# A change to a kernel

A Trainium2 kernel in raw Bass. Each change is traced through the code before it is run; then its result is given, and at the end why.

## The inputs

From the reference program:

~~~python
D_MODEL = 1024
BATCH = 1
SEQ = 512
DEPTH = 2
N_A = DEPTH // 2
N_B = DEPTH - N_A
D_FF = 2816
NORM_EPS = 1e-6
RW_HEAD_DIM = 64
RW_HEADS = D_MODEL // RW_HEAD_DIM
LORA_DECAY = 64
LORA_ICLR = 64
LORA_GATE = 160
RW_GN_EPS = 64e-5
NSA_HEADS = 16
NSA_GROUPS = 4
HEADS_PER_GROUP = NSA_HEADS // NSA_GROUPS
HEAD_DIM = D_MODEL // NSA_HEADS
L_CMP = 32
D_CMP = 16
L_SEL = 64
N_SEL = 16
WINDOW = 512
CMP_HIDDEN = 256
Q_BLK = 32
ROPE_THETA = 10000.0
FORCE_SCORE = 1e6
NEG_INF = -1e30
kernel_name = 'rwkv7_nsa_yoco_macaron'
~~~

The reference program's inputs, by name, type and shape:

~~~text
x: float32 [1, 512, 1024]
norm_ffn1: float32 [2, 1024]
ffn1_w_gate: float32 [2, 1024, 2816]
ffn1_w_up: float32 [2, 1024, 2816]
ffn1_w_down: float32 [2, 2816, 1024]
norm_mix: float32 [2, 1024]
norm_ffn2: float32 [2, 1024]
ffn2_w_gate: float32 [2, 1024, 2816]
ffn2_w_up: float32 [2, 1024, 2816]
ffn2_w_down: float32 [2, 2816, 1024]
rw_mu: float32 [1, 6, 1024]
rw_w_rkv: float32 [1, 3, 1024, 1024]
rw_w0: float32 [1, 1024]
rw_w_lora_a: float32 [1, 1024, 64]
rw_w_lora_b: float32 [1, 64, 1024]
rw_a0: float32 [1, 1024]
rw_a_lora_a: float32 [1, 1024, 64]
rw_a_lora_b: float32 [1, 64, 1024]
rw_g_lora_a: float32 [1, 1024, 160]
rw_g_lora_b: float32 [1, 160, 1024]
rw_k_k: float32 [1, 1024]
rw_k_a: float32 [1, 1024]
rw_r_k: float32 [1, 16, 64]
rw_gn_w: float32 [1, 1024]
rw_gn_b: float32 [1, 1024]
rw_w_o: float32 [1, 1024, 1024]
kv_norm: float32 [1024]
kv_w: float32 [1024, 1536]
kv_k_norm: float32 [3, 64]
cmp_pos_k: float32 [32, 64]
cmp_k_w1: float32 [2048, 256]
cmp_k_w2: float32 [256, 64]
cmp_pos_v: float32 [32, 64]
cmp_v_w1: float32 [2048, 256]
cmp_v_w2: float32 [256, 64]
nsa_w_q: float32 [1, 1024, 1072]
nsa_q_norm: float32 [1, 64]
nsa_w_o: float32 [1, 1024, 1024]
~~~

## The kernel

This version passes the check below. Parts that the changes do not touch are left out, as marked.

~~~python
from contextlib import ExitStack
import numpy as np
import concourse.bass as bass
from concourse import mybir
ALU = mybir.AluOpType
ACT = mybir.ActivationFunctionType
AX = mybir.AxisListType
F32 = mybir.dt.float32
F32R = mybir.dt.float32r
P = 128
T = 512
D = 1024
ND = D // P
F = 2816
NF = F // P
KMAX = 8
# ... lines 17 to 25 left out
        self.nc, self.ins, self.consts = nc, ins, consts
        sb = lambda name, shape, dt=F32: ctx.enter_context(nc.sbuf_tensor(name, shape, dt))
        self.x = sb("x_res", [P, ND, T])
        self.ones = sb("ones", [P, P])
        self.head_ones = sb("head_ones", [P, P])
        self.ident = sb("ident", [P, P])
        self.eps = sb("eps", [P, 2])
        self.row, n = {}, 0
# ... lines 34 to 49 left out
    core.whi = sb("w_hi", [P, SLOTS, KMAX, P], F32R)
    core.wlo = sb("w_lo", [P, SLOTS, KMAX, P], F32R)
def open_stage(core, ctx, tag, names):
    nc = core.nc
    s = {n: nc.alloc_semaphore(f"{n}_{tag}") for n in names}
    sb = lambda name, shape, dt=F32: ctx.enter_context(nc.sbuf_tensor(f"{name}_{tag}", shape, dt))
    ps = lambda name, shape: ctx.enter_context(nc.psum_tensor(f"{name}_{tag}", shape, F32))
# ... lines 57 to 70 left out
def done(unit):
    return unit + (SLOTS + 1)
# ... lines 73 to 78 left out
def load_unit(sp, s, core, slot, count, source, cols=None):
# ... lines 80 to 82 left out
def split_unit(dve, s, core, slot, rounds, count, k, m=P, cols=None):
# ... lines 84 to 92 left out
    nc.vector.tensor_tensor(lo, raw, fp(hi), ALU.subtract).then_inc(s["w_ready"], 1)
def three_passes(core, out, slot, k, hi, lo, first, last):
    nc = core.nc
    whi, wlo = core.whi[:, slot, k], core.wlo[:, slot, k]
    nc.tensor.matmul(out, whi, hi, start=first, stop=False)
    nc.tensor.matmul(out, whi, lo, start=False, stop=False)
    return nc.tensor.matmul(out, wlo, hi, start=False, stop=last)
NORM_SEMS = ["h_hi", "h_lo", "ms_mm", "ms", "rstd", "sq_0", "sq_sum_0"]
def square_tiles(core, act, s, x_done=None, sq="sq", sq_sum="sq_sum"):
# ... lines 102 to 107 left out
def sum_squares(core, pool, s, sq="sq", sq_sum="sq_sum"):
# ... lines 109 to 112 left out
        before = core.sq_sum[:] if d else core.zero[:, 0:1].to_broadcast([P, T])
# ... lines 114 to 116 left out
    def __init__(self, core, s, sb, p_ms, gain, first=False):
        self.first = first
        self.core, self.s, self.gain, self.p_ms = core, s, gain, p_ms
# ... lines 120 to 124 left out
        core, s = self.core, self.s
        A = core.nc.scalar.activation
# ... lines 127 to 152 left out
def ffn(core, tag, x_gain, w_gate, w_up, w_down, ahead):
# ... lines 154 to 158 left out
    with ExitStack() as ctx:
        s, sb, ps = open_stage(core, ctx, tag, FFN_SEMS)
# ... lines 161 to 164 left out
        ahi = sb("ahi", [P, KMAX, T], F32R)
        alo = sb("alo", [P, KMAX, T], F32R)
        p_gate = ps("p_gate", [P, 2, T])
        p_up = ps("p_up", [P, 2, T])
        p_down = ps("p_down", [P, 2, T])
# ... lines 170 to 172 left out
        def _(sp):
            unit = 0
            for f0, nf in groups:
                skip = 1 if f0 == 0 else 0
                with sp.Fori(0, nf // 2 - skip) as i:
                    for j in range(4):
                        w = gate if j % 2 == 0 else up
                        src = w[:, :, bass.ds(2 * P * i + (f0 + 2 * skip + j // 2) * P, P)]
                        load_unit(sp, s, core, j, 4 * i + (unit + 4 * skip + j), src)
                unit += 2 * nf
                with sp.Fori(0, ND // 4) as i:
                    for j in range(4):
                        src = down[:, f0:f0 + nf, bass.ds(4 * P * i + j * P, P)]
# ... lines 186 to 191 left out
            dve.sem_inc(s["w_ready"], SLOTS)
            dve.sem_inc(s["gu_free"], 2)
            dve.sem_inc(s["x_done"], 2)
# ... lines 195 to 224 left out
        def _(pe):
            pe.sem_inc(s["w_free"], SLOTS)
            if not norm.first:
                norm.tensor(pe)
            unit, ftile, dtile = 0, 0, 0
            for f0, nf in groups:
# ... lines 231 to 243 left out
                if f0 == 0:
                    gate_up(0, True)
                    with pe.Fori(0, nf // 2 - 1) as i:
                        gate_up(i + 1, False)
                else:
                    with pe.Fori(0, nf // 2) as i:
# ... lines 250 to 265 stand in the diff
        def _(act):
            act.sem_inc(s["silu"], 1)
            norm.scalar(act)
            ftile = 0
            for f0, nf in groups:
# ... lines 271 to 280 left out
            square_tiles(core, act, s, ("x_done", 2 + (len(groups) - 1) * ND + 1))
# ... lines 282 to 284 left out
            pool.sem_inc(s["a_lo"], 1)
# ... lines 286 to 303 left out
MAIN = ("r", "k", "v")
MIX_SEMS = ["raw0", "raw1", "raw2", "raw3", "w_free", "w_hi", "w_ready", "rstd", "h", "ms_mm", "ms",
            "dx", "mix32", "mix_hi", "mix_lo", "out", "st0", "st1", "st2", "st3", "ready", "pad"]
def mix_project(core, tag, rkv, lora):
# ... lines 308 to 311 left out
    first, n = {}, 0
    for name, _, units in PASSES:
        first[name] = n
# ... lines 315 to 320 left out
    def cols(name, m):
        return slice(P - m, P) if name == "la" else slice(0, m)
    with ExitStack() as ctx:
        s, sb, ps = open_stage(core, ctx, tag, MIX_SEMS)
# ... lines 325 to 364 left out
            dve.sem_inc(s["w_ready"], SLOTS)
# ... lines 366 to 400 left out
        def _(act):
# ... lines 402 to 405 left out
            def round_tile(name, m, slot, d):
                act.wait_ge(s["mix32"], m + 1)
                act.wait_ge(s["ready"], 1)
                dst = mhi[:, buf[name], d] if isinstance(d, int) else flat(mhi[:, buf[name], one(d)])
# ... lines 410 to 412 left out
            for name, _, n in PASSES:
                def step(unit, slot, rounds, e, j):
# ... lines 415 to 418 left out
                    if name in MAIN:
# ... lines 420 to 424 left out
                        dst = rkv[MAIN.index(name)].rearrange("(e p) t -> e p t", p=P)[one(e)].rearrange("a p t -> p (a t)")
# ... lines 426 to 436 left out
        def _(pool):
# ... lines 438 to 440 left out
            def low_tile(name, m, slot, d):
                pool.wait_ge(s["mix_hi"], m + 5)
                pool.wait_ge(s["ready"], 1)
                if isinstance(d, int):
                    dst, hi = mlo[:, buf[name], d], fp(mhi[:, buf[name], d])
                else:
                    dst, hi = flat(mlo[:, buf[name], one(d)]), flat(fp(mhi[:, buf[name], one(d)]))
# ... lines 448 to 457 left out
        def _(pe):
            pe.sem_inc(s["w_free"], SLOTS)
            nc.tensor.matmul(p_ms[:], core.ones[:], core.sq_sum[:], start=True, stop=True).then_inc(s["ms_mm"], 1)
            for name, _, n in PASSES:
                if name in complete:
                    pe.wait_ge(s["mix_lo"], complete[name] + 4)
                def step(unit, slot, rounds, e, j):
# ... lines 465 to 471 left out
                    mm.then_inc(s["w_free"], 1)
                units_of(pe, name, step)
    close_stage(core, s)
PAIR_EVENTS = {
# ... lines 476 to 485 stand in the diff
NC_ = T // C
NT = T // P
KAPPA = float(np.exp(-0.5))
# ... lines 489 to 491 left out
def recurrence(core, tag, rkv, lora, yhi, ylo):
    nc, ins = core.nc, core.ins
    with ExitStack() as ctx:
        s, sb, ps = open_stage(core, ctx, tag, list(PAIR_EVENTS) + ["ready", "consts", "pv", "zeroed"])
        def at(eng, p, name, k):
            eng.wait_ge(s[name], p * PAIR_EVENTS[name] + k)
        def plain(eng):
            eng.sem_inc(s["ready"], 1)
        def steps(eng, prepare, step, finish):
# ... lines 501 to 503 left out
            with eng.Fori(0, ND // 2 - 1) as i:
                step(2 * i + 1, 1, False, False)
                step(2 * i + 2, 0, False, False)
            step(ND - 1, 1, False, True)
            for part in range(FINISH_PARTS):
# ... lines 509 to 517 stand in the diff
        pv = sb("pv", [P, ND, 8])
        cur = slots("cur", [P, 8])
        r, k, v = row("r"), row("k"), row("v")
# ... lines 521 to 527 left out
        sqk, kk0, kf, a1 = (row(n) for n in ("sqk", "kk0", "kf", "a1"))
        inv, kp = sqk, kf
        kk, beta = kk0, a1
        rk = core.sq_sum
# ... lines 532 to 558 stand in the diff
                if not first:
                    at(sp, p - 1, "bon", 1)
                    at(sp, p - 1, "tilde", 4)
                    at(sp, p - 1, "pk", 4)
                    at(sp, p - 1, "sqk", 1)
                for c, dst in enumerate((r, k, v)):
                    src = rkv[c].rearrange("(e p) t -> e p t", p=P)[one(p)].rearrange("a p t -> p (a t)")
# ... lines 566 to 570 left out
                cols = bass.ds(p * P, P)
# ... lines 572 to 582 left out
        def _(pe):
            def prepare(p, slot, part):
# ... lines 585 to 604 left out
                if part == 3:
                    at(pe, p, "rk", 1)
                    at(pe, p, "gsb", 1)
                    nc.tensor.matmul(bank[:, 5], core.head_ones[:], rk[:], start=True, stop=True).then_inc(s["bsum"], 1)
                if part >= 4:
# ... lines 610 to 624 stand in the diff
                    at(pe, p, "sqy", 1)
                    nc.tensor.matmul(bank[:, 6], core.head_ones[:], sqy[:], start=True, stop=True).then_inc(s["var"], 1)
# ... lines 627 to 675 stand in the diff
                    if not last and level < 4:
# ... lines 677 to 719 stand in the diff
                        at(pe, p, "z", 1)
                    else:
                        at(pe, p, "state", c - 1)
                    plain(pe)
                    for h in range(2):
                        hp = slice(C * h, C * h + C)
# ... lines 726 to 739 stand in the diff
                    for c in (2 * t, 2 * t + 1):
                        for h in range(2):
# ... lines 742 to 759 stand in the diff
        def _(act):
            A = nc.scalar.activation
            def prepare(p, slot, part):
# ... lines 763 to 778 left out
                if part == 2:
                    at(act, p, "ce", 1)
                    A(eex[:], ce[:], ACT.Exp, scale=-KAPPA).then_inc(s["eex"], 1)
                    A(ep[:], cc[:], ACT.Exp, scale=-KAPPA).then_inc(s["ep"], 1)
                    A(em[:], cc[:], ACT.Exp, scale=KAPPA).then_inc(s["em"], 1)
                    at(act, p, "qsum", 1)
                    A(q[slot][:], qs[:], ACT.Exp, scale=-KAPPA).then_inc(s["q"], 1)
                    at(act, p, "vturn", 1)
# ... lines 787 to 804 stand in the diff
                    at(act, p, "var", 1)
                    A(rs[:], bank[:, 6], ACT.Ln, scale=1.0 / C, bias=core.eps[:, 1:2]).then_inc(s["lny"], 1)
                    at(act, p, "lny", 1)
                    A(rs[:], rs[:], ACT.Exp, scale=-0.5).then_inc(s["rs"], 1)
                if part == 2:
                    at(act, p, "yn", 3)
                    plain(act)
                    A(flat(yhi[:, one(p)]), yn[:], ACT.Copy).then_inc(s["yhi"], 1)
            def step(p, slot, first, last):
# ... lines 814 to 818 left out
                for part in range(PARTS):
                    if part == 1 and not first:
                        finish(p - 1, 1 - slot, 2)
                    if part == 4:
                        for h in range(2):
                            at(act, p, "au_mm", h + 1)
                            A(au[h][:].rearrange("p t c -> p (t c)"), bank[:, 6 + h], ACT.Copy).then_inc(s["au"], 1)
                    if not last:
                        prepare(p + 1, 1 - slot, part)
            steps(act, prepare, step, finish)
        @block.gpsimd
# ... lines 830 to 836 stand in the diff
                    at(pool, p, "cur", 1)
                    at(pool, p, "loaded", 48)
                    plain(pool)
                    G.tensor_scalar(kk0[:], k[:], c[:, KK:KK + 1], None, ALU.mult).then_inc(s["pk"], 1)
# ... lines 841 to 845 left out
                    G.tensor_tensor(kp[:], k[:], kf[:], ALU.mult).then_inc(s["pk"], 1)
                if part == 1:
                    at(pool, p, "pk", 3)
                    at(pool, p, "inv", 1)
# ... lines 850 to 881 stand in the diff
                    if part == 0 and not first:
                        finish(p - 1, 1 - slot, 2)
            steps(pool, prepare, step, finish)
            pool.wait_ge(s["pair"], ND + 1)
        @block.vector
        def _(dve):
            V = nc.vector
            TT = V.tensor_tensor
# ... lines 890 to 896 left out
                V.tensor_scalar(pv[:, :, c], core.vec(name), a, None, ALU.mult)
            V.tensor_scalar(pv[:, :, OKA], core.vec("rw_k_a"), -0.5, 1.0, ALU.mult, ALU.add).then_inc(s["pv"], 1)
# ... lines 899 to 905 stand in the diff
                    plain(dve)
                    V.tensor_copy(c[:], pv[:, one(p)].rearrange("p a c -> p (a c)")).then_inc(s["cur"], 1)
# ... lines 908 to 933 left out
                    TT(ar[slot][:, :, 1], tiles(r[:]), tiles(ep[:]), ALU.mult).then_inc(s["tilde"], 1)
# ... lines 935 to 940 left out
            def finish(p, slot, part):
                c = cur[slot]
                if part == 0:
                    at(dve, p, "mean", 1)
                    V.scalar_tensor_tensor(out=dev[:], in0=bank[:, 6], scalar=-1.0 / C, in1=ysb[:], op0=ALU.mult,
                                           op1=ALU.add).then_inc(s["dev"], 1)
                if part == 2:
                    at(dve, p, "rs", 1)
                    V.scalar_tensor_tensor(out=yn[:], in0=dev[:], scalar=c[:, GNW:GNW + 1], in1=rs[:], op0=ALU.mult,
                                           op1=ALU.mult).then_inc(s["yn"], 1)
                    at(dve, p, "yn", 1)
                    V.scalar_tensor_tensor(out=yn[:], in0=yn[:], scalar=c[:, GNB:GNB + 1], in1=bon[slot][:], op0=ALU.add,
                                           op1=ALU.add).then_inc(s["yn"], 1)
                    at(dve, p, "yn", 2)
                    TT(yn[:], yn[:], gsb[slot][:], ALU.mult).then_inc(s["yn"], 1)
# ... lines 956 to 976 stand in the diff
                        prepare(p + 1, 1 - slot, level)
# ... lines 978 to 996 stand in the diff
                    V.scalar_tensor_tensor(out=st[:, c + 1], in0=bank[:, 4, c * C:(c + 1) * C], scalar=q[slot][:, c:c + 1],
                                           in1=zq[:, c], op0=ALU.mult, op1=ALU.add).then_inc(s["state"], 1)
            steps(dve, prepare, step, finish)
# ... lines 1000 to 1005 left out
        s, sb, ps = open_stage(core, ctx, tag, ADD_SEMS)
# ... lines 1007 to 1017 left out
            dve.sem_inc(s["w_ready"], SLOTS)
            dve.sem_inc(s["x_done"], 2)
# ... lines 1020 to 1023 left out
                nc.vector.tensor_tensor(core.x[:, u], core.x[:, u], p_out[:, u % 2], ALU.add).then_inc(s["x_done"], 1)
# ... lines 1025 to 1028 left out
            pe.sem_inc(s["w_free"], SLOTS)
# ... lines 1030 to 1038 left out
            square_tiles(core, act, s, ("x_done", 3))
# ... lines 1040 to 1043 left out
G = 4
KIND = G * C
N_CMP = (T - 32) // 16 + 1
CMP_LEN, CMP_STRIDE, CMP_HIDDEN = 32, 16, 256
# ... lines 1048 to 1054 left out
        self.core, self.s, self.w, self.units, self.gains, self.scale = core, s, weights.rearrange("(k p) e -> p k e", p=P), units, gains, scale
# ... lines 1056 to 1062 left out
        self.xt = sb("xt", [P, 4, T])
# ... lines 1064 to 1066 left out
        self.tok = sb("tok", [P, max(1, len(self.turned)), T])
# ... lines 1068 to 1074 left out
        return sum(len(unit[3]) for unit in self.units if unit[0] != "plain")
    def sync(self, sp):
        core, s = self.core, self.s
# ... lines 1078 to 1080 left out
        at = 0
# ... lines 1082 to 1089 left out
        core, s, V = self.core, self.s, self.core.nc.vector
        U = len(self.units)
        dve.sem_inc(s["w_ready"], SLOTS)
# ... lines 1093 to 1115 left out
                V.tensor_tensor(self.xt[0:m, u % 4], self.p_out[0:m, u % 4], self.norm.rstd[0:m], ALU.mult).then_inc(s["xt"], 1)
# ... lines 1117 to 1126 left out
        core, s, T_ = self.core, self.s, self.core.nc.tensor
        U = len(self.units)
        pe.sem_inc(s["w_free"], SLOTS)
# ... lines 1130 to 1167 left out
        core, s, A = self.core, self.s, self.core.nc.scalar.activation
# ... lines 1169 to 1202 left out
    def finish(self, act):
        act.wait_ge(self.s["early"], 16 * sum(unit[0] == "plain" for unit in self.units))
        act.wait_ge(self.s["stored"], 16 * self.stores())
# ... lines 1206 to 1218 left out
        s, sb, ps = open_stage(core, ctx, tag, HEADS_SEMS)
# ... lines 1220 to 1244 left out
        what, half = u * P // KIND, u % (KIND // P)
# ... lines 1246 to 1253 left out
        s, sb, ps = open_stage(core, ctx, "kv", HEADS_SEMS + [
            "tok", "pos", "w1", "w2", "blk", "h1", "gelu", "c2", "sqc", "c_ss", "c_ln", "c_rs", "pos_turned", "pos_copied",
            "kc", "vc", "cout", "c_gain"])
# ... lines 1257 to 1259 left out
        tok = [fp(t[:])[:, 0:G] for t in (heads.norm.hi, heads.norm.lo)]
# ... lines 1261 to 1360 left out
        for pair in range(2):
# ... lines 1362 to 1369 left out
STEPS = attention_steps()
# ... lines 1371 to 1378 left out
def attention(core, tag, q_plain, q_rot, gate_logits, k_rot, v_tok, k_cmp, v_cmp, yhi, ylo):
# ... lines 1380 to 1383 left out
    with ExitStack() as ctx:
        s, sb, ps = open_stage(core, ctx, tag, list(ATTENTION_EVENTS) + ["in0", "in1", "cmp_in0", "cmp_in1", "v_in0", "v_in1", "gl", "consts", "sig", "gt", "gates", "ready",
                                               "split", "rounded"])
        def at(eng, i, name, u):
            kinds = ATTENTION_EVENTS[name]
            whole, u = divmod(u, U)
            count = sum(st[0] in kinds for st in STEPS[:u + 1]) + whole * per_body[name]
            eng.wait_ge(s[name], i * per_body[name] + (per_body[name] + count))
# ... lines 1392 to 1415 left out
        bank = ps("bank", [P, 8, T])
# ... lines 1417 to 1588 left out
        def _(dve):
            V = nc.vector
# ... lines 1591 to 1677 left out
        s, sb, ps = open_stage(core, ctx, "setup", ["const", "rows", "x", "turned", "copied", "filled"])
        nt = T // P
        tok = sb("tok", [P, nt, D])
# ... lines 1681 to 1733 left out
def finish(core, out):
    nc = core.nc
    with ExitStack() as ctx:
        s, sb, ps = open_stage(core, ctx, "finish", ["turned", "copied", "out"])
        nt = T // P
        tok = sb("tok", [P, nt, D])
        turn = ps("turn", [P, 4, T])
        block = ctx.enter_context(nc.Block())
        steps = [(t, q) for t in range(nt) for q in range(2)]
        @block.tensor
        def _(pe):
            for n, (t, q) in enumerate(steps):
                if n >= 4:
                    pe.wait_ge(s["copied"], n - 3)
                for j in range(4):
                    mm = nc.tensor.transpose(turn[:, n % 4, j * P:(j + 1) * P],
                                             core.x[:, 4 * q + j, t * P:(t + 1) * P], core.ident[:])
                mm.then_inc(s["turned"], 1)
        @block.scalar
        def _(act):
            for n, (t, q) in enumerate(steps):
                act.wait_ge(s["turned"], n + 1)
                nc.scalar.activation(tok[:, t, q * T:(q + 1) * T], turn[:, n % 4], ACT.Copy).then_inc(s["copied"], 1)
        @block.sync
        def _(sp):
            dst = out.rearrange("b (t p) d -> t p (b d)", p=P)
            for t in range(nt):
                sp.wait_ge(s["copied"], 2 * t + 2)
                sp.dma_start(dst[t], tok[:, t]).then_inc(s["out"], 16)
            sp.wait_ge(s["out"], 16 * nt)
def program(nc, ins, consts, out):
    with ExitStack() as ctx:
        core = Core(nc, ctx, ins, consts)
# ... lines 1767 to 1773 left out
        with ExitStack() as mixing:
            hold = lambda name, shape, dt=F32: mixing.enter_context(nc.sbuf_tensor(name, shape, dt))
            lora = {n: hold(f"lora_{n}", [P, c, T]) for n, c in (("wa", 1), ("lg", 2))}
            mix_project(core, "mix", rkv, lora)
            yhi, ylo = hold("y_hi", [P, ND, T], F32R), hold("y_lo", [P, ND, T], F32R)
# ... lines 1779 to 1786 left out
        with ExitStack() as mixing:
            hold = lambda name, shape, dt=F32: mixing.enter_context(nc.sbuf_tensor(name, shape, dt))
# ... lines 1789 to 1791 left out
            yhi, ylo = hold("o_hi", [P, ND, T], F32R), hold("o_lo", [P, ND, T], F32R)
            attention(core, "att", q_plain, q_rot, gate_logits, shared["k_rot"], shared["v_tok"], shared["k_cmp"], shared["v_cmp"], yhi, ylo)
            project_add(core, "nwo", yhi, ylo, ins["nsa_w_o"][0], ffn_first_units(*weights(2, 1)))
        half_ffn(2, 1, [])
        finish(core, out)
# ... lines 1797 to 1809 stand in the diff
    rate = (10000.0 ** (-np.arange(half) / half)).astype(np.float32)
    angle = (np.arange(T, dtype=np.float32)[None, :] * rate[:, None]).astype(np.float64)
    t, n = np.arange(T).reshape(NT, P).T[:, :, None], np.arange(N_CMP)[None, None, :]
    tables["c_causal"] = np.where(b > a, -1e30, 0.0)
# ... lines 1814 to 1836 left out
~~~

## The check

Each version is built for the chip and then run in the instruction-level simulator with its race detector on. The run must end, and the outputs must be finite and agree with the reference within bounds. A version can fail by a data race, a semaphore race, a deadlock, NaN or inf, wrong values, a read of memory that it has not written, or a refusal by the build. The simulator fills memory that was never written with NaN and refuses most reads of bytes that still belong to an earlier tile. The race detector takes semaphore waits and drains, with what follows from them, as order. Queue order serves between TensorE's matmuls and transposes, except in the row-tile case below; on another engine it does not order a compute instruction's write after an earlier compute instruction's read, whatever the distance. It also counts as data races, when nothing orders them, two engines on one PSUM bank and 32-partition quadrant, reads included; two matmuls from different row tiles of one tiling mode into one bank and quadrant; and two Pool instructions in which different Q7 cores both read or both write the same 16 partitions, the cores being counted from each operand's start partition. A wait on an engine's compute instruction covers its earlier compute instructions. Most reads of SBUF or PSUM bytes last written under another tensor's name are refused, padding included.

## Change 1, to the kernel above

~~~diff
--- before.py
+++ after.py
@@ -250,16 +250,21 @@
                         gate_up(i, False)
                 unit += 2 * nf
                 ftile += nf
-                with pe.Fori(0, ND // 4) as i:
-                    for j in range(4):
-                        out = p_down[:, j % 2]
-                        pe.wait_ge(s["w_ready"], done(4 * i + (unit + j)))
-                        pe.wait_ge(s["x_done"], 4 * i + (dtile + j + 1))
-                        for k in range(nf):
-                            if j == 0:
-                                pe.wait_ge(s["a_lo"], f0 + k + 2)
-                            mm = three_passes(core, out, j, k, ahi[:, k], alo[:, k], k == 0, k == nf - 1)
-                        mm.then_inc(s["w_free"], 1)
+                for d in range(2):
+                    pe.wait_ge(s["w_ready"], done(unit + d))
+                    pe.wait_ge(s["x_done"], dtile + d + 1)
+                for k in range(nf):
+                    pe.wait_ge(s["a_lo"], f0 + k + 2)
+                    for d in range(2):
+                        mm = three_passes(core, p_down[:, d], d, k, ahi[:, k], alo[:, k], k == 0, k == nf - 1)
+                        if k == nf - 1:
+                            mm.then_inc(s["w_free"], 1)
+                for d in range(2, ND):
+                    pe.wait_ge(s["w_ready"], done(unit + d))
+                    pe.wait_ge(s["x_done"], dtile + d + 1)
+                    for k in range(nf):
+                        mm = three_passes(core, p_down[:, d % 2], d % 4, k, ahi[:, k], alo[:, k], k == 0, k == nf - 1)
+                    mm.then_inc(s["w_free"], 1)
                 unit += ND
                 dtile += ND
         @block.scalar
@@ -476,10 +481,10 @@
     "loaded": 16 * 3, "lora_w": 16 * 4, "cur": 1, "zp": 1, "ap": 1, "tw": 1, "ta": 1, "sqk": 1, "ssk": 1, "clip": 1, "lnk": 1,
     "inv": 1, "sg": 1, "cum": 1, "ctr": 1, "qsum": 1, "cc": 1, "ce": 1, "eex": 1, "ep": 1, "em": 1, "q": 1, "pk": 6,
     "tilde": 4, "rk": 1, "bsum": 1, "bon": 1, "gp": 1, "gsb": 1, "vturn": 1, "vtok": 1, "turn": 3, "tok": 3,
-    "score": 6, "bl": 4, "kl": 4, "nm": 2, "x_init": 6, "lakv": 1, "aw": 1, "g_mm": 10, "g": 10,
-    "x_mm": 10, "x": 10, "au_mm": 2, "au": 2, "rp_mm": 1, "rp": 1, "f_mm": 1, "f": 1, "z_mm": 1, "z": 1,
+    "score": 3, "bl": 2, "kl": 2, "nm": 2, "x_init": 6, "lakv": 1, "aw": 1, "g_mm": 10, "g": 10,
+    "x_mm": 10, "x": 10, "au_mm": 2, "au": 2, "rp_mm": 1, "rp": 1, "f_mm": 1, "f": 1, "z_mm": 1, "z": 1, "within": 1,
     "chain": 6, "state": 6, "y_mm": 1, "ysb": 1, "mean": 1, "dev": 1, "sqy": 1, "var": 1, "lny": 1, "rs": 1,
-    "yn": 3, "yhi": 1, "pair": 1, "pad": 4, "xv": 8, "spread": 4, "ublk": 2,
+    "yn": 3, "yhi": 1, "pair": 1,
 }
 PARTS, FINISH_PARTS = 7, 3
 C = 64
@@ -509,9 +514,9 @@
                 finish(ND - 1, 1, part)
         row = lambda name: sb(name, [P, T])
         slots = lambda name, shape: [sb(f"{name}{n}", shape) for n in range(2)]
-        masks = sb("masks", [P, 2, P])
-        merge = sb("merge", [P, 5, P])
-        first_level = sb("first", [P, 2, P])
+        masks = sb("masks", [P, 2, C])
+        merge = sb("merge", [P, 5, C])
+        first_level = sb("first", [P, 2, C])
         i64 = sb("i64", [P, C])
         resets = row("resets")
         half_log = sb("half_log", [P, 1])
@@ -532,27 +537,28 @@
         bon, gsb = slots("bon", [P, T]), slots("gsb", [P, T])
         ar = slots("ar", [P, NT, 2, P])
         bt, kt = row("bt"), row("kt")
-        bz = [sb(f"bz{h}", [P, T]) for h in range(2)]
-        kz = [sb(f"kz{h}", [P, T]) for h in range(2)]
         vtok, btok, ktok = (slots(n, [P, NT, P]) for n in ("vtok", "btok", "ktok"))
         aw = slots("aw", [P, NT, 2, P])
-        bl = [sb(f"bl{h}", [P, NT, 2, P]) for h in range(2)]
-        kl = [sb(f"kl{h}", [P, NT, 2, P]) for h in range(2)]
-        x = [sb(f"x{h}", [P, NT, P]) for h in range(2)]
-        xt = [sb(f"xt{h}", [P, NT, P]) for h in range(2)]
-        g = [sb(f"g{h}", [P, NT, P]) for h in range(2)]
-        au = g
+        bl = [sb(f"bl{h}", [P, NT, 2, C]) for h in range(2)]
+        kl = [sb(f"kl{h}", [P, NT, 2, C]) for h in range(2)]
+        xx = [sb(f"xx{h}", [P, 2, NT, C]) for h in range(2)]
+        x, xt = [t[:, 0] for t in xx], [t[:, 1] for t in xx]
+        g = [sb(f"g{h}", [P, NT, C]) for h in range(2)]
+        au = [sb(f"au{h}", [P, NT, P]) for h in range(2)]
         rp, ft, zq, st = row("rp"), sb("ft", [P, NC_, C]), sb("zq", [P, NC_, C]), sb("st", [P, NC_, C])
-        bblk, vblk, ublk = (sb(n, [P, NT, 2, 2, C]) for n in ("bblk", "vblk", "ublk"))
         ysb, rs = core.sq[:, 0], core.sq[:, 1]
         dev, sqy, yn = ysb, rs, ysb
         bank = ps("bank", [P, 8, T])
         block = ctx.enter_context(nc.Block())
         def tiles(view):
             return view.rearrange("p (t c) -> p t c", t=NT)
-        def by_chunks(view):
-            return view.rearrange("p t (a c) -> p t a c", a=1).to_broadcast([P, NT, 2, C])
-        chunks = core.head_ones[:].rearrange("p (o a c) -> p o a c", o=1, a=2).to_broadcast([P, NT, 2, C])
+        def half(b):
+            return slice(C * b, C * b + C)
+        def by_parity(view):
+            return view.rearrange("p (t b c) -> p b t c", b=2, c=C)
+        def parity_banks(banks, cols):
+            return bank[:, banks, cols].rearrange("p b (t c) -> p b t c", c=C)
+        quarters = [(b, h) for b in range(2) for h in range(2)]
         @block.sync
         def _(sp):
             def load(p, first):
@@ -610,15 +616,15 @@
                     n = part - 4
                     src = (ar[slot][:, :, 0], tiles(bt[:]), tiles(kt[:]))[n]
                     at(pe, p, "tilde", 4)
-                    if n == 2:
-                        at(pe, p, "tok", 1)
+                    if n:
+                        at(pe, p, "tok", n)
                     for t in range(NT):
-                        mm = nc.tensor.transpose(bank[:, 7 - n % 2, t * P:(t + 1) * P], src[:, t], core.ident[:])
+                        mm = nc.tensor.transpose(bank[:, 6, t * P:(t + 1) * P], src[:, t], core.ident[:])
                     mm.then_inc(s["turn"], 1)
             def finish(p, slot, part):
                 if part == 0:
                     if not (isinstance(p, int) and p == ND - 1):
-                        at(pe, p + 1, "tok", 2)
+                        at(pe, p + 1, "tok", 3)
                     at(pe, p, "ysb", 1)
                     nc.tensor.matmul(bank[:, 6], core.head_ones[:], ysb[:], start=True, stop=True).then_inc(s["mean"], 1)
                 if part == 1:
@@ -627,49 +633,54 @@
             def step(p, slot, first, last):
                 A, V_, B_, K_ = ar[slot], vtok[slot], btok[slot], ktok[slot]
                 at(pe, p, "tilde", 4)
-                at(pe, p, "pad", 4)
                 if first:
                     at(pe, p, "vtok", 1)
                     at(pe, p, "bon", 1)
-                for h in range(2):
-                    for n, rhs in enumerate((bz, kz)):
-                        if h == 1:
-                            at(pe, p, "bl" if n == 0 else "kl", 2)
-                        for t in range(NT):
-                            out = bank[:, 2 * n + t // 2, (t % 2) * 2 * P:(t % 2 + 1) * 2 * P]
-                            mm = nc.tensor.matmul(out, rhs[h][:, t * P:(t + 1) * P], A[:, t].rearrange("p a c -> p (a c)"),
+                plain(pe)
+                for n, left in enumerate((bt, kt)):
+                    for t in range(NT):
+                        for b, h in quarters:
+                            cs = slice(t * P + C * b, t * P + C * b + C)
+                            mm = nc.tensor.matmul(bank[half(b), 2 * n + h, t * P:(t + 1) * P], left[half(h), cs], A[half(h), t, :, half(b)],
                                                   start=True, stop=True)
-                        mm.then_inc(s["score"], 1)
-                        if n == 0 and not first:
-                            finish(p - 1, 1 - slot, h)
-                    if h == 1:
-                        at(pe, p, "tok", 3)
+                    mm.then_inc(s["score"], 1)
+                    if n == 0 and not first:
+                        finish(p - 1, 1 - slot, 0)
+                for t in range(NT):
+                    for b, h in quarters:
+                        cs = slice(t * P + C * b, t * P + C * b + C)
+                        mm = nc.tensor.matmul(bank[half(b), 4 if h == 0 else 7, t * C:(t + 1) * C], A[half(h), t, 0, half(b)],
+                                              bt[half(h), cs], start=True, stop=True)
+                mm.then_inc(s["score"], 1)
+                if not first:
+                    finish(p - 1, 1 - slot, 1)
+                def lak_v():
+                    at(pe, p, "kl", 2)
+                    plain(pe)
                     for t in range(NT):
-                        mm = nc.tensor.matmul(bank[:, 4 if h == 0 else 7, t * P:(t + 1) * P], A[:, t, 0],
-                                              bz[h][:, t * P:(t + 1) * P], start=True, stop=True)
-                    mm.then_inc(s["score"], 1)
-                def lak_v():
-                    at(pe, p, "kl", 4)
-                    for h in range(2):
-                        for t in range(NT):
-                            mm = nc.tensor.matmul(bank[:, 5, (t * 2 + h) * C:(t * 2 + h + 1) * C], kl[h][:, t, 0],
-                                                  V_[:, t, C * h:C * h + C], start=True, stop=True)
+                        for h in range(2):
+                            for b in range(2):
+                                mm = nc.tensor.matmul(bank[half(b), 5, (t * 2 + h) * C:(t * 2 + h + 1) * C], kl[h][half(b), t, 0],
+                                                      V_[half(b), t, half(h)], start=True, stop=True)
                     mm.then_inc(s["lakv"], 1)
                 for level in range(len(LEVELS)):
                     over = level == len(LEVELS) - 1
                     for h in range(2):
                         if level == 0:
                             at(pe, p, "x_init", 3 * h + 3)
-                            at(pe, p, "nm", h + 1)
-                            at(pe, p, "bl", 4)
+                            at(pe, p, "nm", 2)
+                            at(pe, p, "bl", 2)
                             if h == 0:
-                                at(pe, p, "tok", 2)
+                                at(pe, p, "tok", 3)
                             if h == 0 and not first:
                                 at(pe, p - 1, "lny", 1)
                         else:
-                            at(pe, p, "xv", 2 * (level - 1) + h + 1)
+                            at(pe, p, "x", 2 * (level - 1) + h + 1)
+                        plain(pe)
                         for t in range(NT):
-                            mm = nc.tensor.matmul(bank[:, 6 + h, t * P:(t + 1) * P], bl[h][:, t, 0], x[h][:, t], start=True, stop=True)
+                            for b in range(2):
+                                mm = nc.tensor.matmul(bank[half(b), 6 + h, t * C:(t + 1) * C], bl[h][half(b), t, 0], x[h][half(b), t],
+                                                      start=True, stop=True)
                         mm.then_inc(s["g_mm"], 1)
                         if level == 0 and h == 0:
                             lak_v()
@@ -677,43 +688,48 @@
                         prepare(p + 1, 1 - slot, level)
                     for h in range(2):
                         at(pe, p, "g", 2 * level + h + 1)
+                        plain(pe)
                         for t in range(NT):
-                            cs = slice(t * P, (t + 1) * P)
-                            mm = nc.tensor.matmul(bank[:, 2 * h + 1, cs], g[h][:, t], xt[h][:, t], start=True, stop=True)
-                            if not over:
-                                mm = nc.tensor.matmul(bank[:, 2 * h, cs], xt[h][:, t], g[h][:, t], start=True, stop=True)
+                            for b in range(2):
+                                mm = nc.tensor.matmul(bank[half(b), 2 * h, (NT + t) * C:(NT + t + 1) * C], g[h][half(b), t], xt[h][half(b), t],
+                                                      start=True, stop=True)
+                            for b in range(0 if not over else 2, 2):
+                                mm = nc.tensor.matmul(bank[half(b), 2 * h, t * C:(t + 1) * C], xt[h][half(b), t], g[h][half(b), t],
+                                                      start=True, stop=True)
                         mm.then_inc(s["x_mm"], 1)
                 at(pe, p, "aw", 1)
                 for h in range(2):
                     at(pe, p, "x", 8 + h + 1)
+                    plain(pe)
                     for t in range(NT):
-                        mm = nc.tensor.matmul(bank[:, 6 + h, t * P:(t + 1) * P], xt[h][:, t], aw[slot][:, t, h], start=True, stop=True)
+                        for b in range(2):
+                            mm = nc.tensor.matmul(bank[half(b), 6 + h, t * P:(t + 1) * P], xt[h][half(b), t], aw[slot][half(b), t, h],
+                                                  start=True, stop=True)
                     mm.then_inc(s["au_mm"], 1)
-                at(pe, p, "spread", 4)
                 at(pe, p, "au", 2)
+                plain(pe)
                 for t in range(NT):
-                    for h in range(2):
-                        mm = nc.tensor.matmul(bank[C * h:C * h + C, 0, t * P:(t + 1) * P], au[h][:, t, 0:C], bl[h][:, t, 1],
+                    for b, h in quarters:
+                        mm = nc.tensor.matmul(bank[half(h), b, t * C:(t + 1) * C], au[h][half(b), t, 0:C], bl[h][half(b), t, 1],
                                               start=True, stop=True)
                 mm.then_inc(s["rp_mm"], 1)
                 for t in range(NT):
-                    for h in range(2):
-                        mm = nc.tensor.matmul(bank[C * h:C * h + C, 1, t * P:(t + 1) * P], au[h][:, t, 0:C],
-                                              bblk[:, t, h].rearrange("p a c -> p (a c)"), start=True, stop=True)
+                    for b, h in quarters:
+                        mm = nc.tensor.matmul(bank[half(h), b, (NT + t) * C:(NT + t + 1) * C], au[h][half(b), t, 0:C], B_[half(b), t, half(h)],
+                                              start=True, stop=True)
                 mm.then_inc(s["f_mm"], 1)
-                at(pe, p, "ublk", 2)
                 for t in range(NT):
-                    outs = [bank[C * h:C * h + C, 2, t * P:(t + 1) * P] for h in range(2)]
-                    for h in range(2):
-                        nc.tensor.matmul(outs[h], K_[:, t, C * h:C * h + C], vblk[:, t, h].rearrange("p a c -> p (a c)"),
-                                         start=True, stop=False)
-                    for h in range(2):
-                        mm = nc.tensor.matmul(outs[h], B_[:, t, C * h:C * h + C], ublk[:, t, h].rearrange("p a c -> p (a c)"),
+                    cs = slice(t * C, (t + 1) * C)
+                    for b, h in quarters:
+                        nc.tensor.matmul(bank[half(h), 2 + b, cs], K_[half(b), t, half(h)], V_[half(b), t, half(h)], start=True, stop=False)
+                    for b, h in quarters:
+                        mm = nc.tensor.matmul(bank[half(h), 2 + b, cs], B_[half(b), t, half(h)], au[h][half(b), t, C:P],
                                               start=False, stop=True)
                 mm.then_inc(s["z_mm"], 1)
                 if not last:
                     at(pe, p + 1, "vtok", 1)
                     at(pe, p + 1, "bon", 1)
+                    plain(pe)
                 def chain(c):
                     at(pe, p, "f", 1)
                     if c == 1:
@@ -726,14 +742,18 @@
                         state = zq[hp, 0] if c == 1 else st[hp, c]
                         mm = nc.tensor.matmul(bank[hp, 4, c * C:(c + 1) * C], ft[hp, c], state, start=True, stop=True)
                     mm.then_inc(s["chain"], 1)
-                def within(t):
-                    outs = [bank[C * h:C * h + C, 5, t * P:(t + 1) * P] for h in range(2)]
-                    for h in range(2):
-                        nc.tensor.matmul(outs[h], V_[:, t, C * h:C * h + C], kl[h][:, t, 1], start=True, stop=False)
-                    for h in range(2):
-                        nc.tensor.matmul(outs[h], au[h][:, t, C:P], bl[h][:, t, 1], start=False, stop=False)
+                def within():
+                    for t in range(NT):
+                        cs = slice(t * C, (t + 1) * C)
+                        for b, h in quarters:
+                            nc.tensor.matmul(bank[half(h), 5 + 2 * b, cs], V_[half(b), t, half(h)], kl[h][half(b), t, 1], start=(t == 0), stop=False)
+                        for b, h in quarters:
+                            mm = nc.tensor.matmul(bank[half(h), 5 + 2 * b, cs], au[h][half(b), t, C:P], bl[h][half(b), t, 1],
+                                                  start=False, stop=False)
+                    mm.then_inc(s["within"], 1)
                 def before(t):
                     at(pe, p, "rp", 1)
+                    at(pe, p, "within", 1)
                     if t:
                         at(pe, p, "state", 2 * t)
                     plain(pe)
@@ -742,18 +762,16 @@
                             hp = slice(C * h, C * h + C)
                             if c:
                                 state = zq[hp, 0] if c == 1 else st[hp, c]
-                                mm = nc.tensor.matmul(bank[hp, 5, c * C:(c + 1) * C], state, rp[hp, c * C:(c + 1) * C],
-                                                      start=False, stop=(c % 2 == 1))
+                                mm = nc.tensor.matmul(bank[hp, 5 + 2 * (c % 2), t * C:(t + 1) * C], state, rp[hp, c * C:(c + 1) * C],
+                                                      start=False, stop=(t == NT - 1))
                     return mm
+                within()
                 for c in range(1, NC_ - 1):
-                    if c % 2 == 1:
-                        within(c // 2)
                     chain(c)
                     if c % 2 == 1:
                         before(c // 2)
                         if not last:
                             prepare(p + 1, 1 - slot, 4 + c // 2)
-                within(NT - 1)
                 before(NT - 1).then_inc(s["y_mm"], 1)
             steps(pe, prepare, step, finish)
         @block.scalar
@@ -787,18 +805,18 @@
                     A(vtok[slot][:].rearrange("p t c -> p (t c)"), bank[:, 4], ACT.Copy).then_inc(s["vtok"], 1)
                 if part == 4:
                     at(act, p, "turn", 1)
-                    A(aw[slot][:, :, :, 0:C], bank[:, 7].rearrange("p (t h c) -> p t h c", t=NT, h=2), ACT.Copy).then_inc(s["tok"], 1)
+                    A(aw[slot][:, :, :, 0:C], bank[:, 6].rearrange("p (t h c) -> p t h c", t=NT, h=2), ACT.Copy).then_inc(s["tok"], 1)
                 if part == 5:
                     at(act, p, "turn", 2)
                     A(btok[slot][:].rearrange("p t c -> p (t c)"), bank[:, 6], ACT.Copy).then_inc(s["tok"], 1)
                 if part == 6:
                     at(act, p, "turn", 3)
-                    A(ktok[slot][:].rearrange("p t c -> p (t c)"), bank[:, 7], ACT.Copy).then_inc(s["tok"], 1)
+                    A(ktok[slot][:].rearrange("p t c -> p (t c)"), bank[:, 6], ACT.Copy).then_inc(s["tok"], 1)
             def finish(p, slot, part):
                 if part == 0:
                     at(act, p, "y_mm", 1)
                     at(act, p, "pair", 1)
-                    A(ysb[:], bank[:, 5], ACT.Copy).then_inc(s["ysb"], 1)
+                    A(by_parity(ysb), parity_banks(slice(5, 8, 2), slice(0, NT * C)), ACT.Copy).then_inc(s["ysb"], 1)
                     at(act, p, "dev", 1)
                     A(sqy[:], dev[:], ACT.Square).then_inc(s["sqy"], 1)
                 if part == 1:
@@ -830,7 +848,7 @@
         def _(pool):
             G = nc.gpsimd
             pool.sem_inc(s["pair"], 1)
-            eye = core.ident[:].rearrange("p (a c) -> p a c", a=1).to_broadcast([P, NT, P])
+            eye = i64[:].rearrange("p (a c) -> p a c", a=1).to_broadcast([P, NT, C])
             def prepare(p, slot, part):
                 c = cur[slot]
                 if part == 0:
@@ -850,32 +868,22 @@
                     G.tensor_tensor(kk[:], kk0[:], inv[:], ALU.mult).then_inc(s["pk"], 1)
                     at(pool, p, "pk", 5)
                     G.tensor_tensor(beta[:], kk[:], a1[:], ALU.mult).then_inc(s["pk"], 1)
-                if part == 3:
-                    at(pool, p, "tilde", 4)
-                    plain(pool)
-                    for src, dst in ((bt, bz), (kt, kz)):
-                        for h in range(2):
-                            G.tensor_scalar(dst[h][:], src[:], core.head_ones[:, C * h:C * h + 1], None, ALU.mult).then_inc(s["pad"], 1)
             def finish(p, slot, part):
                 if part == 2:
                     at(pool, p, "yhi", 1)
                     plain(pool)
                     G.tensor_tensor(flat(ylo[:, one(p)]), yn[:], flat(fp(yhi[:, one(p)])), ALU.subtract).then_inc(s["pair"], 1)
             def step(p, slot, first, last):
+                if first:
+                    pool.wait_ge(s["consts"], 64)
                 for h in range(2):
-                    m = first_level[:, 1:2].to_broadcast([P, NT, P])
-                    at(pool, p, "bl", 2 * h + 2)
-                    G.tensor_tensor(xt[h][:], bl[h][:, :, 0], m, ALU.mult).then_inc(s["x_init"], 1)
+                    m = first_level[:, 1:2].to_broadcast([P, NT, C])
+                    at(pool, p, "bl", h + 1)
+                    G.tensor_tensor(xt[h], bl[h][:, :, 0], m, ALU.mult).then_inc(s["x_init"], 1)
                     at(pool, p, "x_init", 3 * h + 1)
-                    G.tensor_tensor(xt[h][:], xt[h][:], eye, ALU.add).then_inc(s["x_init"], 1)
+                    G.tensor_tensor(xt[h], xt[h], eye, ALU.add).then_inc(s["x_init"], 1)
                     at(pool, p, "nm", h + 1)
-                    G.tensor_tensor(x[h][:], x[h][:], eye, ALU.add).then_inc(s["x_init"], 1)
-                at(pool, p, "vtok", 1)
-                at(pool, p, "tok", 2)
-                plain(pool)
-                for src, dst in ((vtok[slot], vblk), (btok[slot], bblk)):
-                    for h in range(2):
-                        G.tensor_tensor(dst[:, :, h], by_chunks(src[:, :, C * h:C * h + C]), chunks, ALU.mult).then_inc(s["spread"], 1)
+                    G.tensor_tensor(x[h], x[h], eye, ALU.add).then_inc(s["x_init"], 1)
                 for part in range(PARTS):
                     if not last:
                         prepare(p + 1, 1 - slot, part)
@@ -899,7 +907,7 @@
             dve.wait_ge(s["pv"], 2)
             by_chunk = lambda view: view.rearrange("p (c t) -> p c t", t=C)
             spread = lambda view: view.rearrange("p (c a) -> p c a", a=1).to_broadcast([P, NC_, C])
-            two_masks = masks[:].rearrange("p a c -> p (a c)").rearrange("p (o n) -> p o n", o=1).to_broadcast([P, 2, 2 * P])
+            two_masks = masks[:].rearrange("p a c -> p (a c)").rearrange("p (o n) -> p o n", o=1).to_broadcast([P, NT, P])
             def prepare(p, slot, part):
                 c = cur[slot]
                 if part == 0:
@@ -956,21 +964,20 @@
             def step(p, slot, first, last):
                 if first:
                     dve.wait_ge(s["consts"], 64)
+                for n, dst, name in ((0, bl, "bl"), (1, kl, "kl")):
+                    at(dve, p, "score", n + 1)
+                    for h in range(2):
+                        TT(dst[h][:].rearrange("p t a c -> p t (a c)"), tiles(bank[:, 2 * n + h]), two_masks, ALU.mult).then_inc(s[name], 1)
+                    if n == 0 and not first:
+                        finish(p - 1, 1 - slot, 0)
+                at(dve, p, "score", 3)
                 for h in range(2):
-                    for n, dst, name in ((0, bl[h], "bl"), (1, kl[h], "kl")):
-                        at(dve, p, "score", 3 * h + n + 1)
-                        for half in range(2):
-                            TT(dst[:, 2 * half:2 * half + 2].rearrange("p t a c -> p t (a c)"),
-                               bank[:, 2 * n + half].rearrange("p (t n) -> p t n", t=2), two_masks, ALU.mult).then_inc(s[name], 1)
-                        if h == 0 and n == 0 and not first:
-                            finish(p - 1, 1 - slot, 0)
-                    at(dve, p, "score", 3 * h + 3)
-                    TT(x[h][:], tiles(bank[:, 4 if h == 0 else 7]), first_level[:, 0:1].to_broadcast([P, NT, P]), ALU.mult).then_inc(s["nm"], 1)
+                    TT(x[h], tiles(bank[:, 4 if h == 0 else 7, 0:NT * C]), first_level[:, 0:1].to_broadcast([P, NT, C]), ALU.mult).then_inc(s["nm"], 1)
                 for level in range(len(LEVELS)):
                     over = level == len(LEVELS) - 1
                     for h in range(2):
                         at(dve, p, "g_mm", 2 * level + h + 1)
-                        TT(g[h][:], tiles(bank[:, 6 + h]), merge[:, level:level + 1].to_broadcast([P, NT, P]), ALU.mult).then_inc(s["g"], 1)
+                        TT(g[h][:], tiles(bank[:, 6 + h, 0:NT * C]), merge[:, level:level + 1].to_broadcast([P, NT, C]), ALU.mult).then_inc(s["g"], 1)
                     if level == 0 and not first:
                         finish(p - 1, 1 - slot, 2)
                     if not last:
@@ -978,19 +985,20 @@
                     for h in range(2):
                         at(dve, p, "x_mm", 2 * level + h + 1)
                         if not over:
-                            TT(x[h][:], tiles(bank[:, 2 * h]), x[h][:], ALU.add).then_inc(s["xv"], 1)
-                        TT(xt[h][:], tiles(bank[:, 2 * h + 1]), xt[h][:], ALU.add).then_inc(s["x"], 1)
-                for h in range(2):
-                    at(dve, p, "au", h + 1)
-                    TT(ublk[:, :, h], by_chunks(au[h][:, :, C:P]), chunks, ALU.mult).then_inc(s["ublk"], 1)
+                            both = xx[h][:].rearrange("p a t c -> p (a t c)")
+                            TT(both, bank[:, 2 * h], both, ALU.add).then_inc(s["x"], 1)
+                        else:
+                            TT(xt[h], tiles(bank[:, 2 * h, NT * C:]), xt[h], ALU.add).then_inc(s["x"], 1)
+                at(dve, p, "f_mm", 1)
+                TT(ft[:].rearrange("p (t b) c -> p b t c", b=2), parity_banks(slice(0, 2), slice(NT * C, T)),
+                   i64[:].rearrange("p (o u c) -> p o u c", o=1, u=1).to_broadcast([P, 2, NT, C]), ALU.add).then_inc(s["f"], 1)
                 at(dve, p, "rp_mm", 1)
-                TT(tiles(rp[:]), tiles(bank[:, 0]), ar[slot][:, :, 1], ALU.add).then_inc(s["rp"], 1)
-                at(dve, p, "f_mm", 1)
-                TT(ft[:], by_chunk(bank[:, 1]), i64[:].rearrange("p (o c) -> p o c", o=1).to_broadcast([P, NC_, C]),
-                   ALU.add).then_inc(s["f"], 1)
+                TT(by_parity(rp[:]), parity_banks(slice(0, 2), slice(0, NT * C)), ar[slot][:, :, 1].rearrange("p t (b c) -> p b t c", b=2),
+                   ALU.add).then_inc(s["rp"], 1)
                 at(dve, p, "z_mm", 1)
                 at(dve, p, "q", 1)
-                TT(zq[:], by_chunk(bank[:, 2]), spread(q[slot][:]), ALU.mult).then_inc(s["z"], 1)
+                TT(zq[:].rearrange("p (t b) c -> p b t c", b=2), parity_banks(slice(2, 4), slice(0, NT * C)),
+                   q[slot][:].rearrange("p (t b a) -> p b t a", b=2, a=1).to_broadcast([P, 2, NT, C]), ALU.mult).then_inc(s["z"], 1)
                 at(dve, p, "z", 1)
                 for c in range(1, NC_ - 1):
                     at(dve, p, "chain", c)
@@ -1797,13 +1805,14 @@
 def constants():
     head = np.kron(np.eye(2), np.ones((64, 64)))
     a, b = np.arange(P)[:, None], np.arange(P)[None, :]
-    same = a // C == b // C
-    between = lambda n: (a // (2 * n) == b // (2 * n)) & ((a // n) % 2 == 1) & ((b // n) % 2 == 0)
+    row, col = a % C, np.arange(C)[None, :]
+    between = lambda n: (row // (2 * n) == col // (2 * n)) & ((row // n) % 2 == 1) & ((col // n) % 2 == 0)
+    above = (row // 2 == col // 2) & (row % 2 == 0) & (col % 2 == 1)
     tables = {
         "c_ident": np.eye(P), "c_head_ones": head,
-        "c_masks": np.stack([same & (a < b), same & (a <= b)], 1),
+        "c_masks": np.stack([row < col, row <= col], 1),
         "c_merge": np.stack([between(n) for n in LEVELS], 1),
-        "c_first": np.stack([between(1), between(1).T], 1),
+        "c_first": np.stack([between(1), above], 1),
         "c_i64": a % C == np.arange(C)[None, :],
     }
     half = C // 2
~~~

### Trace

1. Hunks in order.
 - FFN down projection on PE: `p_down`, tiles 0 and 1 interleaved over `k`, the rest unrolled; waits on `w_ready`, `x_done`, `a_lo`.
 - `PAIR_EVENTS`: `score` 3, `bl` and `kl` 2, new `within`, without `pad`, `xv`, `spread`, `ublk`.
 - Tiles: masks 64 wide; `bz`, `kz`, `bblk`, `vblk`, `ublk` removed; `xx` holds x and xt; `au` gets its own tiles.
 - PE: all turns in bank 6; scores, levels, `au`, rp, f, z and within as 64x64 row/column tiles.
 - ACT: turns read from bank 6, `ysb` from banks 5 and 7.
 - Pool: padding and spreading removed, `eye` from `i64`. DVE: new masking, `x`, `f`, `rp`, `zq`. Constants: 64-column tables.

2. FFN. Tile d needs the add of tile d-2: `x_done` starts at 2, so `dtile + d + 1` means d-1 adds beyond earlier groups, exactly through d-2. Trips: d=0 waits 1, d=1 waits 2, d=2 waits 3, d=7 waits 8. Slots are d % 4, as before with `unit` a multiple of 4. `w_free` rises for d=0, then d=1, at k = nf-1, so unit order holds. The two open groups are `p_down[:, 0]` and `p_down[:, 1]`, each 512 fp32, one bank each, so one `first_mm` cannot clear the other's bits. Tile 1 reads `ahi`/`alo` after the same `a_lo` waits.

3. Can PE's new early wait for unit+1 hang? Its slot was freed by a gate/up unit PE already finished, so `w_free` does not block it. It hangs only if DVE waits for down tile 0 before splitting unit+1. That DVE order is left out; two output banks and four slots fit a DVE that runs ahead, but this stays open.

4. Space: the padding and spread tiles free 20 KiB per partition, `bl`/`kl` halve, `au` adds 4 KiB. It shrinks.

5. Row tiles, the main new hazard. Scores write `bank[half(b), 2 * n + h` from rows `half(h)`: each bank has one row tile. The third score uses bank 4 for h=0 and 7 for h=1, likewise one each. `lak_v`, g, x_mm and au write `half(b)` from rows `half(b)`: one row tile per quadrant. rp and f write bank b from rows b; z writes bank 2+b from rows b; within writes 5+2b from rows b. No group mixes row tiles in a bank and quadrant.

6. Between groups: x_mm h=0 puts row tile 1 in bank 0 upper, where score used row tile 0. PE waited for `bl` 2, after the scores were read. Bank 2 is covered by `kl` 2 in `lak_v`. rp then puts row tile 0 into bank 0 upper after `x` 9 and 10. Within puts row tile 0 into bank 5 upper after lakv's row tile 1; `aw` was waited. Bank 7 lower: au's row tile 0, then within's row tile 1, after `au` 2. `before` writes bank 5 upper from row tile 1 after within's row tile 0: `at(pe, p, "within", 1)` closes it, with the increment on the last within matmul. Next pair's third score into bank 4 follows `state` 6; into bank 7 it follows `ysb`, waited in `finish(p - 1, 1 - slot, 0)`.

7. Accumulation bits. z: for each t four starts in four distinct bank-halves, then four additions; a start clears only finished columns' bits. Within starts only at t=0; at t=1..3 the bits are clear, so V overwrites, au adds, and `before` adds. Column 0 of bank 5 gets no `before`, right for the zero state. Chain writes bank 4 and turns write bank 6 meanwhile, so neither clears banks 5 or 7.

8. Bank 6. Turn 1 of p+1 comes after `au` 2; turns 2 and 3 wait for `tok` 1 and 2. Mean waits for `tok` 3 and `ysb`; var waits for `sqy`, after DVE's `dev`; g at level 0 waits for `lny`. Bank 5: bsum of p+1 is read before `at(pe, p + 1, "bon", 1)`, ahead of within. The banks of the left-out prepare parts are unseen; levels now use 0, 2, 6 and 7, a subset of before.

9. DVE against PE in one bank: f and rp share banks 0 and 1. DVE waits `f_mm` before reading either, and PE then writes only 2 and 3. `zq` waits `z_mm`. PE rewrites 0 and 1 in the next pair after `f` and `rp`, 2 and 3 after `z`. Level reads: x_mm of the next level waits for a later `g`, which covers the earlier DVE reads.

10. Counts. `score` 1+1+1; `bl`, `kl`, `nm` 2 each; `x_init` 3 per h, 6; `x` one per level and h, 10, with waits up to 8+2; `tok` 3; `within` 1. All agree with the table.

11. Removed Pool waits. Does Pool now overwrite `kf`, `a1` or `kk0` too early? Its next prepare follows `at(pool, p, "bl", h + 1)`, and DVE's bl comes after its own tilde work and after PE's score, which follows bsum. Closed. `bt`/`kt` are now read by PE scores; DVE rewrites them only inside the levels, after `g_mm`, which covers those matmuls. Pool reads `i64` after the new `consts` 64 wait. Pool rewrites `xt` only after the next pair's bl, past au_mm.

12. Values. Score rows are beta or k tokens of chunk b, columns A tokens: `row < col` and `row <= col` fit. The third score is transposed, and `between(1)` fits; `above` is its transpose. Merge levels never reach across 64 tokens. x_mm puts g^T·xt in columns 256 and up and xt^T·g below, matching the order of `xx`. `aw[half(b), t, h]` holds A's turned rows and lakv. `ft`, `zq`, `rp` and `ysb` map bank b, column t to chunk 2t+b; q's `(t b a)` view agrees. `before(t)` uses `st[hp, c]`: at t=3 it needs st[7], given by state 6.

13. Operand rules. The parity views have three free dims, as the removed `by_chunks` operands had. Reading several PSUM banks in one instruction is allowed per the Trainium skill's advanced details page. Each DVE instruction has one PSUM tensor. The score's moving operand `A[half(h), t, :, half(b)]` is [64, 2, 64] against an output of [64, 128]: equal element counts, legal as an access pattern; whether the builder compares shapes is not stated in the Trainium skill.

14. Deadlock over finish: PE gives score 1, then mean after `ysb`; DVE gives bl, then `dev`; ACT squares it; PE gives scores 2 and 3 before waiting for `sqy`. No cycle. At the tail ND-1 skips the `tok` wait.

15. Weighing: no fault found. The riskiest new access is `before` adding into banks 5 and 7 from another row tile than within, closed by the `within` wait. What stays open is the DVE order in the FFN and the shape of the score operand. A pass is forecast.

Verdict before the run: it passes the check (chance of passing: 80 in 100).

### Result

The version passed the check. It also gave the right result on a Trainium2 chip.

## Why change 1 passed

A near version failed with a data race:

~~~text
PsumBankConflict: PSUM bank conflict (core 0): DVE READ(bank_rec) and the earlier PE WRITE(bank_rec) both use PSUM bank 0, partitions 0-31, and nothing orders them: the earlier instruction is PE instruction #2657 and engine DVE is only synchronized with PE instructions through #2644.
Prior Instruction I-4983 :  PE Matmult out=[dt.float32@bank_rec_set+448:[[4096, 64], [1, 64]]] in=[dt.float32@btok0_rec_set+384:[[512, 64], [1, 64]], dt.float32@au0_rec_set+384:[[512, 64], [1, 64]]] start_tensor_calc=True stop_tensor_calc=True tile_size=(64, 64) tile_position=(0, 0) 
[cut]
~~~

From that version to this one (the hunks that bear on the fault; 4 others are left out):

~~~diff
--- before.py
+++ after.py
@@ -989,10 +990,10 @@
                         else:
                             TT(xt[h], tiles(bank[:, 2 * h, NT * C:]), xt[h], ALU.add).then_inc(s["x"], 1)
+                at(dve, p, "f_mm", 1)
+                TT(ft[:].rearrange("p (t b) c -> p b t c", b=2), parity_banks(slice(0, 2), slice(NT * C, T)),
+                   i64[:].rearrange("p (o u c) -> p o u c", o=1, u=1).to_broadcast([P, 2, NT, C]), ALU.add).then_inc(s["f"], 1)
                 at(dve, p, "rp_mm", 1)
                 TT(by_parity(rp[:]), parity_banks(slice(0, 2), slice(0, NT * C)), ar[slot][:, :, 1].rearrange("p t (b c) -> p b t c", b=2),
                    ALU.add).then_inc(s["rp"], 1)
-                at(dve, p, "f_mm", 1)
-                TT(ft[:].rearrange("p (t b) c -> p b t c", b=2), parity_banks(slice(0, 2), slice(NT * C, T)),
-                   i64[:].rearrange("p (o u c) -> p o u c", o=1, u=1).to_broadcast([P, 2, NT, C]), ALU.add).then_inc(s["f"], 1)
                 at(dve, p, "z_mm", 1)
                 at(dve, p, "q", 1)
~~~

The easiest place to break is DVE's read of banks 0 and 1. The rp and f matmuls share both: rp fills columns `t * C`, f fills `(NT + t) * C`, and PE issues f straight after rp with no wait between.

The near version waited only for `rp_mm` before the `rp` add, so PE could still be writing f. Its message fits exactly. The write at column 448 is (4 + 3) * 64, from `btok0` and `au0` at tile position (0, 0): the f matmul with t=3, b=0, h=0. That is the 13th of the 16 f matmuls, and 2644 + 13 = 2657, so DVE was covered through the last rp matmul only.

This version puts `at(dve, p, "f_mm", 1)` ahead of both adds. The increment sits on the last f matmul, and a wait on it covers the rp matmuls as well. PE's next printed writes go to other banks, and `chain` and `before` wait for `f` and `rp` before the next pair's scores.

The rule comes from the PSUM page, the stated check and the message: two engines on one bank and quadrant need an order, even at disjoint columns. The page records this as a hardware error, so the near version would be at risk on a chip (not run there).

The trace in hindsight. The forecast was right. Step 9 decided it: "DVE waits `f_mm` before reading either" is the line the near version lacked. Step 9 also holds one false statement, "PE then writes only 2 and 3": after f, PE writes z into banks 2 and 3, but also chain into 4, within into 5 and 7, and turns into 6. Banks 0 and 1 still stay untouched by the printed code. Step 15 named the `before` accumulation as the riskiest access, while the near version's race was the one closed in step 9. The pass settles the doubts left in steps 3 and 13: no hang from the unseen DVE order, and the score operand's shape is accepted. Step 8 rested on left-out prepare parts for bank use.

To carry over. When two groups of matmuls are packed into different columns of the same PSUM banks and quadrants, and PE issues the second with no wait for the first group's reader between, check that the reader of the first group also waits for the last matmul of the second, since the conflict goes by bank and quadrant and not by column.
